# A change to a kernel

A Trainium2 kernel in raw Bass. Each change is traced through the code before it is run; then its result is given, and at the end why.

## The inputs

From the reference program:

~~~python
D_MODEL = 1024
BATCH = 1
SEQ = 1024
DEPTH = 1
DEC_BATCH = 8
DEC_SEQ = 1
PAST_LEN = 2048
PAGE_SIZE = 128
N_HEADS = 8
N_KV_HEADS = 2
GQA = N_HEADS // N_KV_HEADS
HEAD_DIM = 64
NSA_WIDTH = N_HEADS * HEAD_DIM
KV_WIDTH = 2 * N_KV_HEADS * HEAD_DIM
N_GATES = 3 * N_HEADS
CMP_LEN = 32
CMP_STRIDE = 16
CMP_RATIO = CMP_LEN // CMP_STRIDE
SEL_BLOCK = 64
N_SELECT = 16
WINDOW = 512
Q_BLOCK = 128
SSM_WIDTH = D_MODEL - NSA_WIDTH
SSM_GROUP = 16
SSM_GROUPS = SSM_WIDTH // SSM_GROUP
SSM_STATE = 64
MIX_WIDTH = NSA_WIDTH + SSM_WIDTH
IN_WIDTH = NSA_WIDTH + 3 * KV_WIDTH + N_GATES + SSM_WIDTH
D_FF = (D_MODEL * 11 // 4 + 127) // 128 * 128
CONV_W = 3
EPS = 1e-6
NEG = -1e30
BIG = 1e30
kernel_name = 'nsa_s5_hybrid_convffn_step'
~~~

The reference program's inputs, by name, type and shape:

~~~text
x_prompt: float32 [1, 1024, 1024]
x_sample: float32 [8, 1, 1024]
cache_kv_cmp: float32 [1, 160, 128, 2, 2, 64]
cache_kv_sel: float32 [1, 160, 128, 2, 2, 64]
cache_kv_win: float32 [1, 8, 512, 2, 2, 64]
state_ssm_re: float32 [1, 8, 32, 64]
state_ssm_im: float32 [1, 8, 32, 64]
state_ffn_conv: float32 [1, 8, 2, 5632]
page_table: int32 [8, 16]
norm_mix: float32 [1, 1024]
w_in: float32 [1, 1024, 1816]
pe_cmp: float32 [1, 2, 32, 64]
w_cmp: float32 [1, 2, 32, 64, 64]
ssm_a_re: float32 [1, 32, 64]
ssm_a_im: float32 [1, 32, 64]
ssm_log_dt: float32 [1, 32]
ssm_b_re: float32 [1, 32, 64, 16]
ssm_b_im: float32 [1, 32, 64, 16]
ssm_c_re: float32 [1, 32, 16, 64]
ssm_c_im: float32 [1, 32, 16, 64]
ssm_d: float32 [1, 512]
w_glu: float32 [1, 512, 1024]
b_glu: float32 [1, 1024]
w_out: float32 [1, 1024, 1024]
norm_ffn: float32 [1, 1024]
w_up: float32 [1, 1024, 5632]
conv_w: float32 [1, 3, 5632]
conv_b: float32 [1, 5632]
w_down: float32 [1, 2816, 1024]
norm_final: float32 [1024]
~~~

## The kernel

This version passes the check below. Parts that the changes do not touch are left out, as marked.

~~~python
import concourse.bass as bass
from concourse import mybir
F32 = mybir.dt.float32
F32R = mybir.dt.float32r
BF16 = mybir.dt.bfloat16
I32 = mybir.dt.int32
U32 = mybir.dt.uint32
ALU = mybir.AluOpType
ACT = mybir.ActivationFunctionType
AX = mybir.AxisListType
P = 128
D_MODEL = 1024
SEQ = 1024
NB = 8
TOK = SEQ + NB
TG = TOK // 3
# ... lines 17 to 20 left out
NSAW = NH * HD
KVW = 2 * NKV * HD
NGATE = 3 * NH
SSMW = D_MODEL - NSAW
# ... lines 25 to 34 left out
G, PS, GC = 32, 64, 16
NJ = G // 2
CH = 8
NCH = SEQ // CH
# ... lines 39 to 51 left out
    def at(name, shape, dtype, offset):
        size = 4 if dtype in (F32, F32R, I32, U32) else 2
        for d in shape[1:]:
            size *= d
        assert BASE + offset + size <= nc.sbuf_usable_end, (name, offset, size)
        return nc.alloc_sbuf_tensor_at(name, shape, dtype, offset=BASE + offset), (offset + size + 31) // 32 * 32
    BASE = 16512
    k.at = at
    k.ident, o = at("ident", [P, P], F32, 0)
    k.ones, o = at("ones", [P, P], F32, o)
    k.identb, o = at("identb", [P, P], BF16, o)
    k.mask_new, o = at("mask_new", [P, P], BF16, o)
# ... lines 64 to 66 left out
    k.vcol, o = at("vcol", [P, 32], F32, o)
# ... lines 68 to 73 left out
    k.off_mix = o
    k.mixT, o = at("mixT", [P, KD, TOK], F32, o)
    k.off_u = o
    k.U, o = at("U", [P, G, CH, GC], F32, o)
    k.us, o = at("us", [NB, SSMW], F32, o)
    k.off_q = o
    k.qT, o = at("qT", [HD, NH, TOK], F32, o)
    k.off_kv = o
# ... lines 82 to 84 left out
    at = k.at
# ... lines 86 to 207 left out
    def invert(self, k, dve, before=0):
# ... lines 209 to 218 left out
        self.factor, _ = k.at(f"factor_{tag}", [P, TOK], F32, place)
# ... lines 220 to 238 left out
def stage_project(nc, k):
    at = k.at
# ... lines 241 to 296 left out
    with nc.Block() as block:
# ... lines 298 to 353 left out
        def _(pe):
            scaling.multiply(pe)
            for j, (kind, t) in enumerate(JOBS):
                bank = 4 * (j % 2)
# ... lines 358 to 403 left out
                if (kind, t) in KK_JOBS:
# ... lines 405 to 410 left out
                    for a in range(4):
                        for n in range(2):
                            for g2 in range(2):
                                half = slice(PS * g2, PS * g2 + PS)
# ... lines 415 to 418 left out
        def leave(eng, copy, half, left, after):
            for j, (kind, t) in enumerate(JOBS):
                bank = 4 * (j % 2)
# ... lines 422 to 473 left out
        def _(dve):
# ... lines 475 to 477 left out
            def tt(o, a, b, op):
# ... lines 479 to 524 left out
            def chunk_powers():
# ... lines 526 to 531 left out
                for m in (1, 2, 4):
                    a = [k.pw[:, n, 1:m + 1] for n in range(2)]
                    b = [bc(k.pw[:, n, m], 1, m) for n in range(2)]
                    tmp = [k.pw_tmp[:, n, 0:m] for n in range(2)]
# ... lines 536 to 545 left out
            def inputs():
                dve.wait_ge(formed, C_T)
                link(dve.tensor_copy(k.CT[:].rearrange("p a j c -> p (a j c)"), k.ps[:, 7, :]))
                dve.wait_ge(b_in, 64)
                dve.wait_ge(k.x_spilled, 16)
                cmul(link, dve, [k.Bb[:, n] for n in range(2)], [bc(B(2 + n), 2, GC) for n in range(2)],
                     [k.Bin[:, n] for n in range(2)], small)
            def weigh_inputs(part):
# ... lines 554 to 557 left out
                if part:
                    dve.sem_inc(bw_made, 1)
            def turns(first, last):
# ... lines 561 to 563 left out
                E = [k.E_early[:, n] for n in range(2)]
                tmp = [k.early_tmp[:, 1, NJ * PS * n:NJ * PS * (n + 1)].rearrange("p (j c) -> p j c", c=PS) for n in range(2)]
# ... lines 566 to 573 left out
                if last == 7:
                    dve.sem_inc(e_made, 1)
            def outputs(part):
# ... lines 577 to 583 left out
                if part:
                    link(dve.tensor_scalar(k.CW_early[:, 1, :, 1:], k.CW_early[:, 1, :, 1:], -1.0, None, ALU.mult))
                    dve.sem_inc(cw_made, 1)
# ... lines 587 to 628 left out
def plan_early(nc, k):
    at = k.at
    def kept(name, parts, width):
        return nc.dram_tensor(name, (parts, width), F32, kind="Internal").ap()
# ... lines 633 to 641 left out
    k.Bb, _ = at("Bb", [P, 2, NJ, GC], F32, tail)
    k.CT, _ = at("CT", [P, 2, NJ, GC], F32, tail + 2048)
    k.dd, _ = at("dd", [GC, G, GC], F32, tail + 4096)
    k.pw_tmp, _ = at("pw_tmp", [P, 2, 4, NJ], F32, tail + 6144)
# ... lines 646 to 655 left out
    k.Bw, _ = at("Bw", [P, 2, NJ, CH, GC], F32, 9216)
    k.early_tmp, _ = at("early_tmp", [P, 2, NJ * P], F32, 9216 + 16384)
    k.CW_early, _ = at("CW_early", [P, 2, NJ, CH + 1, GC], F32, 9216)
    k.bt_stage, _ = at("bt_stage", [P, 2, 512], F32, 9216 + 18432)
    k.kk_stage, _ = at("kk_stage", [GC, 8, P], F32, 9216 + 18432)
    k.w_c, _ = at("w_c", [P, 2, SUB // 2, 2, HD], F32, 9216 + 24576)
    k.uc_early, _ = at("uc_early", [P, G, NCH], F32, 9216)
    k.Cin, _ = at("Cin", [GC, 2, G, PS], F32, k.off_u)
    k.E_early, _ = at("E_early", [P, 2, NJ, NCH], F32, k.off_u)
# ... lines 665 to 671 left out
def stage_compress(nc, k):
    at = k.at
    k.tile, _ = at("tile", [P, 2, SUB, 2 * NKV, HD], F32, k.off_mix)
# ... lines 675 to 697 left out
    with nc.Block() as block:
        @block.sync
        def _(sp):
            for x in range(2):
                for h in range(NKV):
                    sp.dma_start(k.tile[NSUBP:NP_ROWS, 0, :, 2 * x + h, :],
                                 k.dram["pe_cmp"][0, x].rearrange("(r s) d -> r s d", r=2)).then_inc(prompt_in, 16)
            sp.wait_ge(*k.cmp_rows_stored)
            sp.dma_start(k.tile[0:NSUBP, 0].rearrange("n s c d -> n (s c d)"),
                         k.dram["p_kv_cmp"][0, 0].rearrange("(n s) x h d -> n (s x h d)", s=SUB)).then_inc(prompt_in, 16)
# ... lines 708 to 781 left out
        def _(act):
# ... lines 783 to 787 left out
            def shift(j, n):
# ... lines 789 to 791 left out
                act.activation(k.late[:, j % 2, :, :, 0:n],
                               k.ps[HD:P, 4 + 2 * (j % 2):6 + 2 * (j % 2), 0:2 * P].rearrange("p h (x n) -> p h x n", x=2)[:, :, :, 0:n],
                               ACT.Copy).then_inc(shifted, 1)
# ... lines 795 to 817 left out
def stage_attend(nc, k):
    at = k.at
# ... lines 820 to 824 left out
    k.kT, _ = at("kT", [P, 2, NKV, SEQ], F32R, k.off_mix)
    k.oacc, _ = at("oacc", [P, NT, NSAW], F32, k.off_mix + 4 * TOK * 4)
# ... lines 827 to 831 left out
    k.part, o = at("part", [P, GQA, HD], F32, o)
# ... lines 833 to 840 left out
    k.k_up, _ = at("k_up", [P, 4, 4 * P], F32R, o - 8192)
# ... lines 842 to 936 left out
        sel, win, _ = blocks_of(i)
# ... lines 938 to 989 left out
    for u, (step, _) in enumerate(FEEDS):
# ... lines 991 to 1018 left out
    with nc.Block() as block:
        @block.sync
        def _(sp):
# ... lines 1022 to 1033 left out
            sp.dma_start(k.BT[:].rearrange("p n j q -> p (n j q)"), k.bt_kept).then_inc(k.bt_back, 16)
            sp.dma_start(k.E[:].rearrange("p n j c -> p (n j c)"), k.e_kept).then_inc(k.e_back, 16)
            sp.wait_ge(s_valued, order_of["p value", 1, FILLS - 1, 1] + 1)
            sp.dma_start(k.uc[:].rearrange("p g n -> p (g n)"), k.u_kept).then_inc(k.u_back, 16)
        @block.tensor
        def _(pe):
# ... lines 1040 to 1066 left out
            for step in ORDER:
                kind, g, *rest = step
                i, kvh = GROUPS[min(g, len(GROUPS) - 1)]
                if kind == "look":
                    br, h0, nh, b_lo, b_hi = rest
# ... lines 1072 to 1094 left out
                elif kind == "turn":
                    pe.wait_ge(reduced, looks)
                    wait_bank(pe, looks)
                    pe.transpose(k.ps[0:ROWS, look_bank(looks), 0:P], k.top[:, g % 2].rearrange("p b h -> p (b h)"),
                                 k.ident[:]).then_inc(looked, 1)
# ... lines 1100 to 1222 left out
                elif kind == "o turn":
                    to_turn(step)
                    pe.wait_ge(s_weighed, order_of["o keep", g] + 1)
                    pe.transpose(k.ps[:, TURN, 0:P], k.o_row[:], k.ident[:]).then_inc(s_turned, 1)
        @block.scalar
        def _(act):
            act.activation(k.glog[:, 0:NT], k.kv[:, 0:NT, 3 * KVW:], ACT.Exp, scale=-1.0)
            act.activation(k.glog[0:NB, NT], k.kv[0:NB, NT, 3 * KVW:], ACT.Exp, scale=-1.0).then_inc(gated, 1)
            for c in range(4):
                act.wait_ge(k_turned, c + 1)
                act.activation(k.k_up[:, c], k.ps[:, c, :], ACT.Copy).then_inc(k_upper, 1)
                act.wait_ge(k_upper, c + 1)
                for kvh in range(NKV):
                    act.activation(k.kT[0:HD, c // 2, kvh, 4 * P * (c % 2):4 * P * (c % 2 + 1)], k.k_up[HD * kvh:HD * (kvh + 1), c],
                                   ACT.Copy).then_inc(k_split, 1)
            act.wait_ge(v_turned, 1)
            act.wait_ge(v_set, 1)
            act.activation(k.vc1[:, :, 0:HD], k.ps[:, 6, 0:P].rearrange("p (h d) -> p h d", h=NKV), ACT.Copy).then_inc(v_kept, 1)
            act.wait_ge(k.u_spilled, 16)
            act.activation(k.knT[:].rearrange("p a b -> p (a b)"), k.ps[:, 6, 2 * P:2 * P + 2 * NB], ACT.Copy).then_inc(v_kept, 1)
            def upper(g):
                if g >= 2:
                    act.wait_ge(scored, scores_to(g - 2, CMP))
                for half in range(2):
                    act.activation(k.q_up[HD * half:HD * half + HD, g % 2], q_of(g), ACT.Copy).then_inc(q_upper, 1)
            scores = values = 0
            for step in ORDER:
# ... lines 1250 to 1262 left out
                elif kind == "vc keep":
                    act.wait_ge(s_turned, order_of["vc turn", g] + 1)
                    act.activation(k.vcs[0:NCMP].rearrange("p b r -> p (b r)"), k.ps[0:NCMP, TURN, :], ACT.Copy).then_inc(s_kept, 1)
                elif kind == "key keep":
# ... lines 1267 to 1270 left out
                    act.activation(k.keyT[:, bb], k.ps[:, TURN, :], ACT.Copy).then_inc(s_kept, 1)
# ... lines 1272 to 1277 left out
                elif kind == "p keep":
# ... lines 1279 to 1282 left out
                    act.activation(k.pT[:].rearrange("p a r -> p (a r)"), k.ps[:, TURN, :], ACT.Copy).then_inc(s_kept, 1)
                elif kind == "new keep":
                    act.wait_ge(s_turned, order_of["new turn", g] + 1)
                    act.activation(k.dT[:].rearrange("b a r -> b (a r)"), k.ps[0:NB, TURN, 0:2 * P], ACT.Copy).then_inc(s_kept, 1)
# ... lines 1287 to 1378 left out
        def _(dve):
# ... lines 1380 to 1398 left out
            dve.sem_inc(gated, 1)
            link(dve.tensor_scalar(k.gates[:, 0, 0::3], k.gates[:, 0, 0::3], k.seen_cmp[:, 0:1], None, ALU.mult))
            for c in range(4):
                dve.wait_ge(k_upper, c + 1)
                for kvh in range(NKV):
                    rows = slice(HD * kvh, HD * (kvh + 1))
                    dve.tensor_tensor(k.kT[HD:P, c // 2, kvh, 4 * P * (c % 2):4 * P * (c % 2 + 1)], k.ps[rows, c, :],
                                      k.k_up[rows, c].bitcast(F32), ALU.subtract).then_inc(k_split, 1)
# ... lines 1407 to 1419 left out
            dve.tensor_tensor(k.kc[HD:P, :, 0:HD], kcp, k.kc[0:HD, :, 0:HD].bitcast(F32), ALU.subtract).then_inc(kc_split, 1)
# ... lines 1421 to 1431 left out
            for step in ORDER:
                kind, g, *rest = step
                i, kvh = GROUPS[min(g, len(GROUPS) - 1)]
                if kind == "look":
                    br, h0, nh, b_lo, b_hi = rest
# ... lines 1437 to 1443 left out
                elif kind == "merge":
# ... lines 1445 to 1447 left out
                    else:
                        dve.sem_inc(reduced, 1)
# ... lines 1450 to 1460 left out
                elif kind == "out":
# ... lines 1462 to 1475 left out
                    if br == SEL:
                        dve.sem_inc(added, 2)
                    else:
                        dve.tensor_tensor(acc, k.part[:], acc, ALU.add).then_inc(added, 2)
# ... lines 1480 to 1511 left out
                elif kind == "score keep":
                    f, = rest
                    dve.wait_ge(s_scored, order_of["key score", g, f] + 1)
                    if f < FILLS - 1:
                        dve.tensor_tensor(k.sbuf[:, 4 * P * f:4 * P * (f + 1)].rearrange("r (s a b) -> r s a b", s=4, b=4),
                                          k.ps[:, ROW, :].rearrange("r (s a b) -> r s a b", s=4, b=4),
                                          bc(bc(k.imp[:, 3, 0:NSEL - 1], 1, 4), 3, 4), ALU.add).then_inc(s_taken, 1)
# ... lines 1519 to 1532 left out
                elif kind == "o keep":
# ... lines 1534 to 1536 left out
                    dve.sem_inc(s_weighed, 1)
# ... lines 1538 to 1545 left out
def stage_turn_attention(nc, k):
# ... lines 1547 to 1549 left out
    with nc.Block() as block:
        @block.tensor
        def _(pe):
            for i in range(NT):
                for a in range(4):
                    mm = pe.transpose(k.ps[:, i, a * P:a * P + P], k.oacc[:, i, a * P:a * P + P], k.ident[:])
                mm.then_inc(turned, 1)
        @block.scalar
        def _(act):
            for i in range(0, NT, 2):
                act.wait_ge(turned, i + 1)
                act.activation(k.mixT[:, 0:4, i * P:i * P + P], k.ps[:, i, :].rearrange("p (a q) -> p a q", a=4), ACT.Copy)
        @block.vector
        def _(dve):
            for i in range(1, NT, 2):
                dve.wait_ge(turned, i + 1)
                dve.tensor_copy(k.mixT[:, 0:4, i * P:i * P + P], k.ps[:, i, :].rearrange("p (a q) -> p a q", a=4))
            dve.tensor_copy(k.mixT[:, 0:4, SEQ:TOK], k.osT[:])
def cmul(link, dve, out, a, b, tmp, conj=False):
    link(dve.tensor_tensor(tmp[0], a[0], b[0], ALU.mult))
    link(dve.tensor_tensor(tmp[1], a[1], b[1], ALU.mult))
    link(dve.tensor_tensor(out[0], tmp[0], tmp[1], ALU.add if conj else ALU.subtract))
    link(dve.tensor_tensor(tmp[0], a[0], b[1], ALU.mult))
    link(dve.tensor_tensor(tmp[1], a[1], b[0], ALU.mult))
    link(dve.tensor_tensor(out[1], tmp[0], tmp[1], ALU.subtract if conj else ALU.add))
def plan_ssm(nc, k):
    at = k.at
    k.BT, o = at("BT", [P, 2, NJ, P], F32, k.off_q)
    k.E, o = at("E", [P, 2, NJ, NCH], F32, o)
    k.uc, _ = at("uc", [P, G, NCH], F32, k.off_u)
    k.CW, o = at("CW", [P, 2, NJ, CH + 1, GC], F32, k.off_kv)
    k.TZ, o = at("TZ", [P, G, P], F32, o)
    k.off_tt = o
    k.tt, o = at("tt", [P, 2, NJ, NCH], F32, o)
    k.off_decay = o
    k.decay, o = at("decay", [P, NJ, NCH], F32, o)
    k.off_z = o
    k.Z, _ = at("Z", [P, 2, NJ, NCH], F32, o)
    k.H, o = at("H", [P, 2, NJ, NCH + 1], F32, o)
    k.PB, o = at("PB", [P, 9, NJ], F32, o)
    k.h0, o = at("h0", [P, 2, NB * NJ], F32, o)
    k.h1, o = at("h1", [P, 2, NJ * NB], F32, o)
    k.usT, o = at("usT", [GC, G, NB], F32, o)
# ... lines 1593 to 1608 stand in the diff
    cw_back = nc.alloc_semaphore("cw_back")
    pb_back = nc.alloc_semaphore("pb_back")
    h_in = nc.alloc_semaphore("h_in")
    k0_in = nc.alloc_semaphore("k0_in")
    w_in = nc.alloc_semaphore("w_glu_in")
    us_turned = nc.alloc_semaphore("us_turned")
    us_kept = nc.alloc_semaphore("us_kept")
    h_turned = nc.alloc_semaphore("h_turned")
# ... lines 1617 to 1622 stand in the diff
    h_made = nc.alloc_semaphore("h_made")
    ends_made = nc.alloc_semaphore("ends_made")
    ends_turned = nc.alloc_semaphore("ends_turned")
    ends_kept = nc.alloc_semaphore("ends_kept")
    ssm_out = nc.alloc_semaphore("ssm_out")
    ys_ready = nc.alloc_semaphore("ys_ready")
    ys_kept = nc.alloc_semaphore("ys_kept")
    y_ready = nc.alloc_semaphore("y_ready")
    y_kept = nc.alloc_semaphore("yt_kept")
# ... lines 1632 to 1642 stand in the diff
        def _(sp):
            sp.dma_start(k.PB[:].rearrange("p a j -> p (a j)"), k.pb_kept).then_inc(pb_back, 16)
            for n, h in enumerate((k.dram["state_ssm_re"], k.dram["state_ssm_im"])):
                sp.dma_start(k.hrow[:, n], h[0].rearrange("b (j g) p -> (b j) (g p)", g=2)).then_inc(h_in, 16)
            kk = k.kk_kept.rearrange("c (g q) -> c g q", q=P)
            sp.dma_start(k.K0[:], kk[:, :, 0:GC]).then_inc(k0_in, 16)
            sp.dma_start(k.CW[:].rearrange("p n j s c -> p (n j s c)"), k.cw_kept).then_inc(cw_back, 16)
            sp.wait_ge(zeroed, 1)
            for s in range(CH):
# ... lines 1652 to 1658 stand in the diff
                mm = pe.transpose(k.ps[0:GC, 0, g * NB:g * NB + NB], k.us[:, g * GC:g * GC + GC], k.ident[0:NB, 0:NB])
            mm.then_inc(us_turned, 1)
            pe.wait_ge(h_in, 32)
            for n in range(2):
                mm = pe.transpose(k.ps[:, 1, n * P:n * P + P], k.hrow[:, n], k.ident[:])
            mm.then_inc(h_turned, 1)
            pe.wait_ge(k.bt_back, 16)
            pe.wait_ge(k.u_back, 16)
            pe.wait_ge(us_kept, 1)
            pe.wait_ge(h_kept, 1)
            for n in range(2):
                for j in range(NJ):
                    for g2 in range(2):
                        mm = pe.matmul(k.ps[PS * g2:PS * g2 + PS, 4 * n + j // 4, j % 4 * P:j % 4 * P + P],
                                       k.BT[:, n, j, PS * g2:PS * g2 + PS], k.uc[:, 2 * j + g2, :], start=True, stop=True)
            mm.then_inc(bu, 1)
            pe.wait_ge(s_read, 1)
            for n in range(2):
# ... lines 1677 to 1705 stand in the diff
                    for g2 in range(2):
                        half = slice(PS * g2, PS * g2 + PS)
                        mm = pe.matmul(k.ps[:, 2 * (j // 4) + g2, j % 4 * P:j % 4 * P + P], k.H[half, n, j, 0:NCH],
                                       k.CW[half, n, j, 1:].rearrange("p s c -> p (s c)"), start=False,
# ... lines 1710 to 1743 stand in the diff
            pool.wait_ge(pb_back, 16)
# ... lines 1745 to 1750 stand in the diff
            act.activation(k.usT[:].rearrange("c g b -> c (g b)"), k.ps[0:GC, 0, 0:G * NB], ACT.Copy).then_inc(us_kept, 1)
# ... lines 1752 to 1762 stand in the diff
                for g2 in range(2):
                    for a in range(4):
# ... lines 1765 to 1787 stand in the diff
            link = Link(dve, st_link)
            dve.wait_ge(k.e_back, 16)
            E = [k.E[:, n] for n in range(2)]
            tmp = [k.tt[:, n] for n in range(2)]
# ... lines 1792 to 1813 stand in the diff
            h0 = [k.h0[:, n].rearrange("p (b j) -> p b j", j=NJ) for n in range(2)]
            A = [bc(k.PB[:, n], 1, NB) for n in range(2)]
            h1 = [k.h1[:, n].rearrange("p (b j) -> p b j", j=NJ) for n in range(2)]
            t2 = [k.decay[:, n].rearrange("p (b j) -> p b j", j=NJ) for n in range(2)]
            cmul(link, dve, h1, A, h0, t2)
            for n in range(2):
                link(dve.tensor_tensor(k.ends[:, 0, n].rearrange("p (b j) -> p b j", j=NJ), h1[n],
# ... lines 1821 to 1833 stand in the diff
def stage_w_out(nc, k):
    at = k.at
    k.mix_rest, _ = at("mix_rest", [P, KD, TOK], F32R, k.off_mix)
    k.mix_up, o = at("mix_up", [P, KD, TOK], F32R, k.off_u)
    k.w_out_sb, o = at("w_out_sb", [P, KD, D_MODEL], F32, o)
    k.wo_split, o = at("wo_split", [P, 2, 2, KD, P], F32R, o)
    k.sq_ffn, o = at("sq_ffn", [P, 2, TOK], F32, o)
    mean = Mean(nc, "ffn")
    w_in = nc.alloc_semaphore("w_out_in")
    m_upper = nc.alloc_semaphore("m_upper")
    m_split = nc.alloc_semaphore("m_split")
    w_upper = nc.alloc_semaphore("wo_upper")
    w_rest = nc.alloc_semaphore("wo_rest")
    product = nc.alloc_semaphore("o_product")
    added = nc.alloc_semaphore("o_added")
    def columns(d):
        return k.w_out_sb[:, :, d * P:d * P + P]
    with nc.Block() as block:
        @block.sync
        def _(sp):
            for q in range(4):
                sp.dma_start(k.w_out_sb[:, :, 2 * P * q:2 * P * (q + 1)],
                             k.dram["w_out"][0].rearrange("(a p) n -> p a n", p=P)[:, :, 2 * P * q:2 * P * (q + 1)]).then_inc(w_in, 16)
                sp.wait_ge(w_in, 16 * (q + 1))
        @block.tensor
        def _(pe):
            for d in range(KD):
# ... lines 1861 to 1864 left out
                for a in range(KD):
                    if d == 0:
                        pe.wait_ge(m_split, a + 1)
                    for m, (wn, x) in enumerate(((0, k.mix_up), (0, k.mix_rest), (1, k.mix_up))):
                        for c in range(3):
                            mm = pe.matmul(k.ps[:, 4 * (d % 2) + c, 0:TG], k.wo_split[:, d % 2, wn, a, :],
                                           x[:, a, c * TG:c * TG + TG], start=(a == 0 and m == 0), stop=(a == KD - 1 and m == 2))
# ... lines 1872 to 1876 left out
        def _(act):
            def upper(d):
                act.wait_ge(w_in, 16 * (d // 2 + 1))
                if d >= 2:
                    act.wait_ge(product, d - 1)
                act.activation(k.wo_split[:, d % 2, 0], columns(d), ACT.Copy).then_inc(w_upper, 1)
            for a in range(KD):
                act.activation(k.mix_up[:, a], k.mixT[:, a], ACT.Copy).then_inc(m_upper, 1)
# ... lines 1885 to 1893 left out
        def _(pool):
            for d in range(KD):
                pool.wait_ge(w_upper, d + 1)
                pool.tensor_tensor(k.wo_split[:, d % 2, 1], columns(d), k.wo_split[:, d % 2, 0].bitcast(F32), ALU.subtract
                                   ).then_inc(w_rest, 1)
        @block.vector
        def _(dve):
            for a in range(KD):
                dve.wait_ge(m_upper, a + 1)
                dve.tensor_tensor(k.mix_rest[:, a], k.mixT[:, a], k.mix_up[:, a].bitcast(F32), ALU.subtract).then_inc(m_split, 1)
            dve.wait_ge(k.x_back, 16)
            for d in range(KD):
                dve.wait_ge(product, d + 1)
                x = k.xT[:, d].rearrange("p (c t) -> p c t", c=3)
                dve.tensor_tensor(x, k.ps[:, 4 * (d % 2):4 * (d % 2) + 3, 0:TG], x, ALU.add).then_inc(added, 1)
            mean.gather(k, dve)
def plan_ffn(nc, k):
    at = k.at
    k.h_rest, _ = at("h_rest", [P, KD, TOK], F32R, k.off_mix)
# ... lines 1913 to 1922 left out
    k.hist_row, _ = at("hist_row", [2 * NB, 2 * DFF], F32, o)
# ... lines 1924 to 1927 left out
def stage_ffn(nc, k):
# ... lines 1929 to 1968 left out
    with nc.Block() as block:
# ... lines 1970 to 1991 left out
        def _(pe):
# ... lines 1993 to 2010 left out
            def down(d):
                bank = (4, 0, 4, 0, 0, 4, 0, 4)[d]
                product(bank, lambda n: k.wd_split[:, n, d, :], lambda n: k.gated[:, n], True, True).then_inc(down_done, 1)
# ... lines 2014 to 2067 left out
        def _(act):
            act.dma_start(k.hist_row[:], k.dram["state_ffn_conv"][0].rearrange("b r n -> (b r) n")).then_inc(hist_in, 16)
            act.dma_start(k.dram["s_ffn_conv"][0, :, 0], k.dram["state_ffn_conv"][0, :, 1]).then_inc(hist_out, 16)
            act.dma_start(k.gain_row[:], k.dram["norm_final"].partition_broadcast(P)).then_inc(hist_out, 16)
            def upper(f, z, loaded):
                act.wait_ge(loaded, f * 16 + 16)
                act.activation(k.w_split[:, z, 0], k.w_raw[:, z], ACT.Copy).then_inc(w_upper, 1)
# ... lines 2075 to 2077 left out
            for a in range(KD):
                act.wait_ge(scaling.normed, a + 1)
                act.activation(k.h_up[:, a], k.mixT[:, a], ACT.Copy).then_inc(h_upper, 1)
# ... lines 2081 to 2084 left out
            def leave(f, z):
                act.wait_ge(up_done, f * 2 + (z + 1))
                src = k.ps[:, 4 * z:4 * z + 3, 0:TG]
                act.activation(k.hu[:, z, 2:].rearrange("p (c t) -> p c t", c=3), src, ACT.Copy).then_inc(left, 1)
# ... lines 2089 to 2091 left out
            def body(f, first, last):
# ... lines 2093 to 2104 left out
                act.activation(k.gated[:, 0], k.cv[:, 1], ACT.Copy).then_inc(gated_upper, 1)
# ... lines 2106 to 2108 left out
                act.activation(k.wd_split[:, 0], k.wd_raw[:], ACT.Copy).then_inc(w_upper, 1)
            steps(act, body)
            for n in range(NL):
                act.wait_ge(turned, n + 2)
                act.activation(k.last_row[:, 4 * P * n:4 * P * (n + 1)], k.ps[0:NB + 2, 3 + 4 * (n % 2), :], ACT.Copy).then_inc(kept, 1)
            act.wait_ge(kept, NL + 2)
            act.dma_start(k.dram["p_ffn_conv"][0, 0], k.last_row[0:2, :]).then_inc(out, 16)
            act.dma_start(k.dram["s_ffn_conv"][0, :, 1], k.last_row[2:, :]).then_inc(out, 16)
# ... lines 2117 to 2121 left out
        def _(pool):
            def rest(z):
                pool.tensor_tensor(k.w_split[:, z, 1], k.w_raw[:, z], k.w_split[:, z, 0].bitcast(F32), ALU.subtract).then_inc(w_rest, 1)
            def note(f, z):
                pool.wait_ge(left, f * 2 + (z + 1))
                pool.tensor_copy(k.last[:, at_step(f + z * NF), :].rearrange("p f t -> p (f t)"),
                                 k.hu[:, z, SEQ:TOK + 2]).then_inc(noted, 1)
# ... lines 2129 to 2131 left out
            def body(f, first, last):
# ... lines 2133 to 2141 left out
                pool.tensor_tensor(k.wd_split[:, 1], k.wd_raw[:], k.wd_split[:, 0].bitcast(F32), ALU.subtract).then_inc(w_rest, 1)
            steps(pool, body)
        @block.vector
        def _(dve):
            dve.sem_inc(added, 8)
# ... lines 2147 to 2156 left out
            def add(f, d):
                bank = (4, 0, 4, 0, 0, 4, 0, 4)[d]
                dve.wait_ge(down_done, f * 8 + (d - 7))
                x = k.xT[:, d].rearrange("p (c t) -> p c t", c=3)
                dve.tensor_tensor(x, k.ps[:, bank:bank + 3, 0:TG], x, ALU.add).then_inc(added, 1)
            def convolve(f, z):
# ... lines 2163 to 2165 left out
                for n, (w, done, value) in enumerate(((w1, own, f * 2 + (z + 2)), (w0, convolved, None))):
                    dve.scalar_tensor_tensor(k.cv[:, z, 0:SEQ], k.hu[:, z, 1 - n:SEQ + 1 - n], w, k.cv[:, z, 0:SEQ],
                                             ALU.mult, ALU.add)
                    dve.scalar_tensor_tensor(k.cv[:, z, SEQ:TOK], old[:, :, 1 - n], w, k.cv[:, z, SEQ:TOK],
                                             ALU.mult, ALU.add).then_inc(done, 1)
                    if value is not None:
                        dve.wait_ge(own, value)
            def body(f, first, last):
# ... lines 2174 to 2185 left out
                dve.tensor_tensor(k.gated[:, 1], k.cv[:, 1], k.gated[:, 0].bitcast(F32), ALU.subtract).then_inc(gated_rest, 1)
# ... lines 2187 to 2190 left out
def stage_results(nc, k):
    at = k.at
    k.y_row, o = at("y_row", [P, NT, D_MODEL], F32, k.off_u)
    k.ys_row, _ = at("ys_row", [NB, D_MODEL], F32, o)
    turned = nc.alloc_semaphore("y_turned")
    kept = nc.alloc_semaphore("y_kept")
    out = nc.alloc_semaphore("y_out")
    k.stores.append((out, 16 * (NT + 1)))
    with nc.Block() as block:
        @block.tensor
        def _(pe):
            for t in range(NT + 1):
                n = P if t < NT else NB
                for half in range(2):
                    if 2 * t + half >= 8:
                        pe.wait_ge(kept, 2 * t + half - 7)
# ... lines 2207 to 2211 left out
        def _(dve):
            dve.wait_ge(k.gain_in, 32)
            for t in range(NT + 1):
                n = P if t < NT else NB
                for half in range(2):
                    dve.wait_ge(turned, 2 * t + half + 1)
                    cols = slice(512 * half, 512 * half + 512)
                    dve.scalar_tensor_tensor(k.y_row[:, t, cols] if t < NT else k.ys_row[:, cols], k.ps[0:n, (2 * t + half) % 8, :],
                                             k.stat[0:n, 3, t:t + 1], k.gain_row[0:n, cols], ALU.mult, ALU.mult).then_inc(kept, 1)
        @block.sync
        def _(sp):
            for t in range(NT):
                sp.wait_ge(kept, 2 * t + 2)
                sp.dma_start(k.dram["y_prompt"][0, t * P:t * P + P, :], k.y_row[:, t]).then_inc(out, 16)
            sp.wait_ge(kept, 2 * NT + 2)
            sp.dma_start(k.dram["y_sample"].rearrange("b s d -> (b s) d"), k.ys_row[:]).then_inc(out, 16)
def build(nc, k, upto=99):
    k.ps = nc.alloc_psum_tensor("ps", [P, 8, 512], F32)
# ... lines 2230 to 2257 left out
def kernel(**inputs):
# ... lines 2259 to 2265 left out
    k.dram = {}
    for name in INPUTS:
        a = _np.ascontiguousarray(inputs[name])
        arrays[f"in_{name}"] = a
        k.dram[name] = nc.dram_tensor(f"in_{name}", a.shape, _mybir.dt.from_np(a.dtype), kind="ExternalInput").ap()
    for name, shape in OUTPUTS.items():
        k.dram[name] = nc.dram_tensor(f"out_{name}", shape, _mybir.dt.float32, kind="ExternalOutput").ap()
# ... lines 2273 to 2275 left out
~~~

## The check

Each version is built for the chip and then run in the instruction-level simulator with its race detector on. The run must end, and the outputs must be finite and agree with the reference within bounds. A version can fail by a data race, a semaphore race, a deadlock, NaN or inf, wrong values, a read of memory that it has not written, or a refusal by the build. The simulator fills memory that was never written with NaN and refuses most reads of bytes that still belong to an earlier tile.

## Change 1, to the kernel above

~~~diff
--- before.py
+++ after.py
@@ -1593,16 +1593,21 @@
     k.K0, o = at("K0", [GC, G, GC], F32, o)
     k.hrow, o = at("hrow", [P, 2, P], F32, o)
     k.ends, o = at("ends", [P, 3, 2, P], F32, o)
+    k.ysT, o = at("ysT", [P, 4, NB], F32, o)
     k.bt_back = nc.alloc_semaphore("bt_back")
     k.e_back = nc.alloc_semaphore("e_back")
     k.u_back = nc.alloc_semaphore("u_back")
 def stage_ssm(nc, k):
     at = k.at
     k.Y, _ = at("Y", [P, CH, SSMW], F32, k.off_tt)
-    k.w_glu_sb, o = at("w_glu_sb", [P, 4, 2 * SSMW], F32, k.off_q)
-    k.gT, _ = at("gT", [P, 4, TOK], F32, o)
+    k.w_glu_sb, o = at("w_glu_sb", [P, 4, 2, SSMW], F32, k.off_q)
+    k.w_glu_rest, _ = at("w_glu_rest", [P, 4, 2, SSMW], F32R, k.off_q)
+    k.w_glu_up, _ = at("w_glu_up", [P, 4, 2, SSMW], F32R, k.off_u)
+    k.g_up, _ = at("g_up", [P, 4, TOK], F32R, o)
+    k.g_rest, _ = at("g_rest", [P, 4, TOK], F32R, k.off_kv)
     k.ys, _ = at("ys", [NB, SSMW], F32, k.off_u + 16384)
     k.sig, _ = at("sig", [P, 2, TOK], F32, k.off_z)
+    k.half, _ = at("half", [P, 2, 2 * TOK], F32, k.off_mix + 4 * TOK * 4)
     k.x_back = nc.alloc_semaphore("x_back")
     zeroed = nc.alloc_semaphore("tz_zeroed")
     tz_in = nc.alloc_semaphore("tz_in")
@@ -1617,6 +1622,16 @@
     h_kept = nc.alloc_semaphore("h_kept")
     bu = nc.alloc_semaphore("bu")
     s_read = nc.alloc_semaphore("s_read")
+    z_half = nc.alloc_semaphore("z_half")
+    z_made = nc.alloc_semaphore("z_made")
+    scanned = nc.alloc_semaphore("scanned")
+    h_half = nc.alloc_semaphore("h_half")
+    tz_done = nc.alloc_semaphore("tz_done")
+    ys_turned = nc.alloc_semaphore("ys_turned")
+    ysT_kept = nc.alloc_semaphore("ysT_kept")
+    ysT_rest = nc.alloc_semaphore("ysT_rest")
+    wg_upper = nc.alloc_semaphore("wg_upper")
+    wg_rest = nc.alloc_semaphore("wg_rest")
     bus = nc.alloc_semaphore("bus")
     bus_read = nc.alloc_semaphore("bus_read")
     decayed = nc.alloc_semaphore("decayed")
@@ -1632,11 +1647,17 @@
     g_turned = nc.alloc_semaphore("g_turned")
     g_act = nc.alloc_semaphore("g_act")
     g_dve = nc.alloc_semaphore("g_dve")
+    g_split = nc.alloc_semaphore("g_split")
+    glu_gate = nc.alloc_semaphore("glu_gate")
     glu = nc.alloc_semaphore("glu")
     sigm = nc.alloc_semaphore("sigm")
     glu_out = nc.alloc_semaphore("glu_out")
     k.stores.append((ssm_out, 64))
     st_link = nc.alloc_semaphore("st_link")
+    def in_g(g, x, half):
+        return g[:, x, 0:SEQ].rearrange("p (n t) -> p n t", t=CH)[:, :, 4 * half:4 * half + 4]
+    def out_g(x, half):
+        return k.ps[:, 2 * (x % 2) + half, :].rearrange("p (t n) -> p n t", t=4)
     nc.clear_and_free_semaphores(k.attend_sems)
     with nc.Block() as block:
         @block.sync
@@ -1652,7 +1673,8 @@
                 sp.dma_start(k.TZ[GC * s:GC * s + GC, :, (CH - 1 - s) * GC:], kk[:, :, 0:(s + 1) * GC]).then_inc(tz_in, 16)
             sp.dma_start(k.xT[:].rearrange("p a t -> p (a t)"), k.x_kept).then_inc(k.x_back, 16)
             sp.wait_ge(bus, 1)
-            sp.dma_start(k.w_glu_sb[:], k.dram["w_glu"][0].rearrange("(a p) n -> p a n", p=P)).then_inc(w_in, 16)
+            sp.dma_start(k.w_glu_sb[:].rearrange("p a z n -> p a (z n)"), k.dram["w_glu"][0].rearrange("(a p) n -> p a n", p=P)
+                         ).then_inc(w_in, 16)
         @block.tensor
         def _(pe):
             for g in range(G):
@@ -1677,29 +1699,44 @@
                 for j in range(NJ):
                     for g2 in range(2):
                         c = (n * NJ + j) * NB
-                        mm = pe.matmul(k.ps[PS * g2:PS * g2 + PS, 0, c:c + NB], k.BT[0:GC, n, j, PS * g2:PS * g2 + PS],
+                        mm = pe.matmul(k.ps[PS * g2:PS * g2 + PS, 4, c:c + NB], k.BT[0:GC, n, j, PS * g2:PS * g2 + PS],
                                        k.usT[:, 2 * j + g2, :], start=True, stop=True)
             mm.then_inc(bus, 1)
             pe.wait_ge(cw_back, 16)
             pe.wait_ge(k0_in, 16)
             for j in range(NJ):
                 for g2 in range(2):
-                    pe.matmul(k.ps[0:NB, 2 + g2, j * GC:j * GC + GC], k.usT[:, 2 * j + g2, :], k.K0[:, 2 * j + g2, :],
+                    pe.matmul(k.ps[0:NB, 5 + g2, j * GC:j * GC + GC], k.usT[:, 2 * j + g2, :], k.K0[:, 2 * j + g2, :],
                               start=True, stop=False)
                 for n in range(2):
                     for g2 in range(2):
                         half = slice(PS * g2, PS * g2 + PS)
-                        mm = pe.matmul(k.ps[0:NB, 2 + g2, j * GC:j * GC + GC], k.h0[half, n, j::NJ], k.CW[half, n, j, 1],
+                        mm = pe.matmul(k.ps[0:NB, 5 + g2, j * GC:j * GC + GC], k.h0[half, n, j::NJ], k.CW[half, n, j, 1],
                                        start=False, stop=(n == 1))
             mm.then_inc(ys_ready, 1)
             pe.wait_ge(tz_in, 16 * CH)
+            pe.wait_ge(s_read, 2)
             pe.wait_ge(bus_read, 1)
+            def open_bank(bank):
+                pe.matmul(k.ps[:, bank, :], k.identb[:], k.mask_new[:, 0:1].broadcast_to([P, 512]), start=True, stop=False)
+            def inputs(g):
+                return pe.matmul(k.ps[:, 2 * (g // 8) + g % 2, g // 2 % 4 * P:g // 2 % 4 * P + P], k.uc[:, g, :], k.TZ[:, g, :],
+                                 start=False, stop=False)
+            for bank in range(4):
+                open_bank(bank)
+            for g in range(G // 2):
+                inputs(g)
             pe.wait_ge(ys_kept, 2)
-            for bank in range(8):
-                pe.matmul(k.ps[:, bank, :], k.identb[:], k.mask_new[:, 0:1].broadcast_to([P, 512]), start=True, stop=False)
-            for g in range(G):
-                pe.matmul(k.ps[:, 2 * (g // 8) + g % 2, g // 2 % 4 * P:g // 2 % 4 * P + P], k.uc[:, g, :], k.TZ[:, g, :],
-                          start=False, stop=False)
+            for a in range(4):
+                mm = pe.transpose(k.ps[:, 7, a * NB:a * NB + NB], k.ys[:, a * P:a * P + P], k.ident[0:NB, 0:NB])
+            mm.then_inc(ys_turned, 1)
+            for bank in range(4, 7):
+                open_bank(bank)
+            pe.wait_ge(ysT_kept, 1)
+            open_bank(7)
+            for g in range(G // 2, G):
+                mm = inputs(g)
+            mm.then_inc(tz_done, 1)
             for n in range(2):
                 pe.wait_ge(h_made, n + 1)
                 for j in range(NJ):
@@ -1710,34 +1747,34 @@
                                        stop=(n == 1 and j % 4 == 3))
                     if n and j % 4 == 3:
                         mm.then_inc(y_ready, 1)
-            pe.wait_ge(y_kept, 8)
-            for t in range(CH):
-                for a in range(4):
-                    mm = pe.transpose(k.ps[:, t, a * P:a * P + P], k.Y[:, t, a * P:a * P + P], k.ident[:])
+            for x in range(4):
+                pe.wait_ge(y_kept, 2 * (x + 1))
+                if x >= 2:
+                    pe.wait_ge(g_split, 2 * (x - 1))
+                for t in range(CH):
+                    mm = pe.transpose(k.ps[:, 2 * (x % 2) + t // 4, t % 4 * P:t % 4 * P + P], k.Y[:, t, x * P:x * P + P], k.ident[:])
                 mm.then_inc(g_turned, 1)
-            pe.wait_ge(g_act, 1)
-            for a in range(4):
-                mm = pe.transpose(k.ps[:, 0, a * NB:a * NB + NB], k.ys[:, a * P:a * P + P], k.ident[0:NB, 0:NB])
-            mm.then_inc(g_turned, 1)
-            pe.wait_ge(ends_made, 1)
-            pe.wait_ge(g_dve, 2)
-            for n in range(2):
-                pe.transpose(k.ps[0:NJ, 3, n * P:n * P + P], k.ends[:, 2, n, 0:NJ], k.ident[:])
-            for n in range(2):
-                mm = pe.transpose(k.ps[:, 3, (2 + n) * P:(3 + n) * P], k.ends[:, 0, n, :], k.ident[:])
-            mm.then_inc(ends_turned, 1)
-            pe.wait_ge(w_in, 16)
-            pe.wait_ge(g_act, 4)
-            pe.wait_ge(g_dve, 5)
+            pe.wait_ge(ysT_rest, 1)
             for b in range(4):
-                if b:
-                    pe.wait_ge(glu_out, b)
-                for z in range(2):
+                pe.wait_ge(wg_rest, b + 1)
+                for z in (1, 0):
+                    if b:
+                        pe.wait_ge(sigm if z else glu_out, b)
                     for a in range(4):
-                        for c in range(3):
-                            mm = pe.matmul(k.ps[:, 4 * z + c, 0:TG], k.w_glu_sb[:, a, z * SSMW + b * P:z * SSMW + (b + 1) * P],
-                                           k.gT[:, a, c * TG:c * TG + TG], start=(a == 0), stop=(a == 3))
-                mm.then_inc(glu, 1)
+                        if b == 0 and z == 1:
+                            pe.wait_ge(g_split, 2 * (a + 1))
+                        for m, (w, x) in enumerate(((k.w_glu_up, k.g_up), (k.w_glu_up, k.g_rest), (k.w_glu_rest, k.g_up))):
+                            for c in range(3):
+                                mm = pe.matmul(k.ps[:, 4 * z + c, 0:TG], w[:, a, z, b * P:(b + 1) * P], x[:, a, c * TG:c * TG + TG],
+                                               start=(a == 0 and m == 0), stop=(a == 3 and m == 2))
+                    mm.then_inc(glu_gate if z else glu, 1)
+                if b == 0:
+                    pe.wait_ge(ends_made, 1)
+                    for n in range(2):
+                        pe.transpose(k.ps[0:NJ, 7, n * P:n * P + P], k.ends[:, 2, n, 0:NJ], k.ident[:])
+                    for n in range(2):
+                        mm = pe.transpose(k.ps[:, 7, (2 + n) * P:(3 + n) * P], k.ends[:, 0, n, :], k.ident[:])
+                    mm.then_inc(ends_turned, 1)
         @block.gpsimd
         def _(pool):
             pool.memset(k.TZ[:], 0.0).then_inc(zeroed, 1)
@@ -1745,6 +1782,24 @@
             pool.tensor_copy(k.decay[:], bc(k.PB[:, 4], 2, NCH)).then_inc(decayed, 1)
             pool.wait_ge(decayed, 1)
             pool.memset(k.decay[:, :, 0:1], 0.0).then_inc(decayed, 1)
+            flat = lambda a: a.rearrange("p j c -> p (j c)")
+            pool.wait_ge(z_half, 1)
+            pool.tensor_tensor(k.Z[:, 0], k.tt[:, 0], k.tt[:, 1], ALU.add).then_inc(z_made, 1)
+            pool.wait_ge(scanned, 1)
+            pool.tensor_tensor(k.half[:, 0, 0:NJ * NCH], flat(k.E[:, 1]), flat(k.tt[:, 1]), ALU.mult).then_inc(h_half, 1)
+            pool.tensor_tensor(k.half[:, 1, 0:NJ * NCH], flat(k.E[:, 0]), flat(k.tt[:, 1]), ALU.mult).then_inc(h_half, 1)
+            pool.wait_ge(w_in, 16)
+            pool.wait_ge(tz_done, 1)
+            for b in range(4):
+                cols = slice(b * P, (b + 1) * P)
+                pool.tensor_copy(k.w_glu_up[:, :, :, cols], k.w_glu_sb[:, :, :, cols]).then_inc(wg_upper, 1)
+                pool.wait_ge(wg_upper, b + 1)
+                pool.tensor_tensor(k.w_glu_rest[:, :, :, cols], k.w_glu_sb[:, :, :, cols], k.w_glu_up[:, :, :, cols].bitcast(F32),
+                                   ALU.subtract).then_inc(wg_rest, 1)
+                if b == 0:
+                    pool.wait_ge(ysT_kept, 2)
+                    pool.tensor_tensor(k.g_rest[:, :, SEQ:TOK], k.ysT[:], k.g_up[:, :, SEQ:TOK].bitcast(F32), ALU.subtract
+                                       ).then_inc(ysT_rest, 1)
         @block.scalar
         def _(act):
             act.wait_ge(us_turned, 1)
@@ -1752,11 +1807,13 @@
             act.wait_ge(h_turned, 1)
             act.activation(k.h0[:].rearrange("p a b -> p (a b)"), k.ps[:, 1, 0:2 * P], ACT.Copy).then_inc(h_kept, 1)
             act.wait_ge(bus, 1)
-            act.activation(k.ends[:, 1].rearrange("p n q -> p (n q)"), k.ps[:, 0, 0:2 * P], ACT.Copy).then_inc(bus_read, 1)
+            act.activation(k.ends[:, 1].rearrange("p n q -> p (n q)"), k.ps[:, 4, 0:2 * P], ACT.Copy).then_inc(bus_read, 1)
             act.wait_ge(ys_ready, 1)
             for g2 in range(2):
                 act.activation(k.ys[:].rearrange("b (j g c) -> b g j c", g=2, c=GC)[:, g2],
-                               k.ps[0:NB, 2 + g2, 0:NJ * GC].rearrange("b (j c) -> b j c", c=GC), ACT.Gelu_apprx_tanh).then_inc(ys_kept, 1)
+                               k.ps[0:NB, 5 + g2, 0:NJ * GC].rearrange("b (j c) -> b j c", c=GC), ACT.Gelu_apprx_tanh).then_inc(ys_kept, 1)
+            act.wait_ge(ys_turned, 1)
+            act.activation(k.ysT[:], k.ps[:, 7, 0:4 * NB].rearrange("p (a n) -> p a n", a=4), ACT.Copy).then_inc(ysT_kept, 1)
             Y = k.Y[:].rearrange("p t (x a g c) -> p x g a t c", x=4, a=4, g=2)
             for x in range(4):
                 act.wait_ge(y_ready, x + 1)
@@ -1765,23 +1822,29 @@
                         ins = act.activation(Y[:, x, g2, a], k.ps[:, 2 * x + g2, a * P:a * P + P].rearrange("p (t c) -> p t c", c=GC),
                                              ACT.Gelu_apprx_tanh)
                     ins.then_inc(y_kept, 1)
-            for t in range(0, CH, 2):
-                act.wait_ge(g_turned, t + 1)
-                act.activation(k.gT[:, :, t:SEQ:CH], k.ps[:, t, :].rearrange("p (a n) -> p a n", a=4), ACT.Copy).then_inc(g_act, 1)
+            act.wait_ge(ysT_kept, 1)
+            act.activation(k.g_up[:, :, SEQ:TOK], k.ysT[:], ACT.Copy).then_inc(ysT_kept, 1)
+            for x in (2, 3):
+                act.wait_ge(g_turned, x + 1)
+                for half in range(2):
+                    act.activation(in_g(k.g_up, x, half), out_g(x, half), ACT.Copy).then_inc(g_act, 1)
+            def sigmoid(b):
+                act.wait_ge(glu_gate, b + 1)
+                if b >= 2:
+                    act.wait_ge(glu_out, b - 1)
+                act.activation(k.sig[:, b % 2].rearrange("p (c t) -> p c t", c=3), k.ps[:, 4:7, 0:TG], ACT.Sigmoid,
+                               bias=k.vcol[:, 28 + b:29 + b]).then_inc(sigm, 1)
+            sigmoid(0)
             act.wait_ge(ends_turned, 1)
-            act.activation(k.ends[0:NJ, 1], k.ps[0:NJ, 3, 0:2 * P].rearrange("p (n q) -> p n q", n=2), ACT.Copy).then_inc(ends_kept, 1)
-            act.activation(k.ends[:, 2], k.ps[:, 3, 2 * P:4 * P].rearrange("p (n q) -> p n q", n=2), ACT.Copy).then_inc(ends_kept, 1)
+            act.activation(k.ends[0:NJ, 1], k.ps[0:NJ, 7, 0:2 * P].rearrange("p (n q) -> p n q", n=2), ACT.Copy).then_inc(ends_kept, 1)
+            act.activation(k.ends[:, 2], k.ps[:, 7, 2 * P:4 * P].rearrange("p (n q) -> p n q", n=2), ACT.Copy).then_inc(ends_kept, 1)
             act.wait_ge(ends_kept, 2)
             for n, out in enumerate((k.dram["p_ssm_re"], k.dram["p_ssm_im"])):
                 act.dma_start(out[0, 0].rearrange("(j g) p -> j (g p)", g=2), k.ends[0:NJ, 1, n]).then_inc(ssm_out, 16)
             for n, out in enumerate((k.dram["s_ssm_re"], k.dram["s_ssm_im"])):
                 act.dma_start(out[0].rearrange("b (j g) p -> (b j) (g p)", g=2), k.ends[:, 2, n]).then_inc(ssm_out, 16)
-            for b in range(4):
-                act.wait_ge(glu, b + 1)
-                if b >= 2:
-                    act.wait_ge(glu_out, b - 1)
-                act.activation(k.sig[:, b % 2].rearrange("p (c t) -> p c t", c=3), k.ps[:, 4:7, 0:TG], ACT.Sigmoid,
-                               bias=k.vcol[:, 28 + b:29 + b]).then_inc(sigm, 1)
+            for b in range(1, 4):
+                sigmoid(b)
             act.wait_ge(ssm_out, 64)
         @block.vector
         def _(dve):
@@ -1792,22 +1855,44 @@
             dve.wait_ge(bu, 1)
             S = [k.ps[:, 4 * n:4 * n + 4, :].rearrange("p x (a c) -> p (x a) c", c=NCH) for n in range(2)]
             Z = [k.Z[:, n] for n in range(2)]
-            cmul(link, dve, Z, E, S, tmp, conj=True)
-            dve.sem_inc(s_read, 1)
+            flat = lambda a: a.rearrange("p j c -> p (j c)")
+            half = [k.half[:, n, 0:NJ * NCH] for n in range(2)]
+            shaped = [h.rearrange("p (j c) -> p j c", c=NCH) for h in half]
+            link(dve.tensor_tensor(tmp[1], E[1], S[1], ALU.mult))
+            dve.tensor_tensor(shaped[0], E[0], S[1], ALU.mult).then_inc(s_read, 1)
+            dve.tensor_tensor(tmp[0], E[0], S[0], ALU.mult).then_inc(z_half, 1)
+            dve.tensor_tensor(shaped[1], E[1], S[0], ALU.mult).then_inc(s_read, 1)
+            dve.wait_ge(s_read, 2)
+            link(dve.tensor_tensor(Z[1], shaped[0], shaped[1], ALU.subtract))
             dve.wait_ge(decayed, 2)
-            flat = lambda a: a.rearrange("p j c -> p (j c)")
-            for n in range(2):
-                link(dve.tensor_tensor_scan(flat(tmp[n]), flat(k.decay[:]), flat(Z[n]), 0.0, ALU.mult, ALU.add))
+            dve.wait_ge(z_made, 1)
+            dve.tensor_tensor_scan(flat(tmp[1]), flat(k.decay[:]), flat(Z[1]), 0.0, ALU.mult, ALU.add).then_inc(scanned, 1)
+            link(dve.tensor_tensor_scan(flat(tmp[0]), flat(k.decay[:]), flat(Z[0]), 0.0, ALU.mult, ALU.add))
+            dve.wait_ge(scanned, 1)
             H = [k.H[:, n, :, 1:] for n in range(2)]
             link(dve.memset(k.H[:, :, :, 0:1], 0.0))
             link(dve.tensor_tensor(k.decay[:], E[0], tmp[0], ALU.mult))
-            link(dve.tensor_tensor(H[0], E[1], tmp[1], ALU.mult))
-            link(dve.tensor_tensor(H[0], k.decay[:], H[0], ALU.subtract))
-            dve.sem_inc(h_made, 1)
-            link(dve.tensor_tensor(k.decay[:], E[0], tmp[1], ALU.mult))
-            link(dve.tensor_tensor(H[1], E[1], tmp[0], ALU.mult))
-            link(dve.tensor_tensor(H[1], k.decay[:], H[1], ALU.add))
-            dve.sem_inc(h_made, 1)
+            dve.wait_ge(h_half, 1)
+            dve.tensor_tensor(H[0], k.decay[:], shaped[0], ALU.subtract).then_inc(h_made, 1)
+            dve.wait_ge(h_made, 1)
+            link(dve.tensor_tensor(k.decay[:], E[1], tmp[0], ALU.mult))
+            dve.wait_ge(h_half, 2)
+            dve.tensor_tensor(H[1], k.decay[:], shaped[1], ALU.add).then_inc(h_made, 1)
+            dve.wait_ge(h_made, 2)
+            def split(x):
+                dve.wait_ge(g_turned, x + 1)
+                if x == 0:
+                    dve.wait_ge(y_ready, 4)
+                for part in range(2):
+                    if x < 2:
+                        dve.tensor_copy(in_g(k.g_up, x, part), out_g(x, part)).then_inc(g_dve, 1)
+                        dve.wait_ge(g_dve, 2 * x + part + 1)
+                    else:
+                        dve.wait_ge(g_act, 2 * (x - 2) + part + 1)
+                    dve.tensor_tensor(in_g(k.g_rest, x, part), out_g(x, part), in_g(k.g_up, x, part).bitcast(F32), ALU.subtract
+                                      ).then_inc(g_split, 1)
+            for x in range(4):
+                split(x)
             dve.wait_ge(bus_read, 1)
             dve.wait_ge(h_kept, 1)
             dve.wait_ge(pb_back, 16)
@@ -1821,13 +1906,9 @@
                                        k.ends[:, 1, n].rearrange("p (j b) -> p b j", b=NB), ALU.add))
             link(dve.tensor_copy(k.ends[:, 2, :, 0:NJ], k.H[:, :, :, NCH]))
             dve.sem_inc(ends_made, 1)
-            for t in range(1, CH, 2):
-                dve.wait_ge(g_turned, t + 1)
-                dve.tensor_copy(k.gT[:, :, t:SEQ:CH], k.ps[:, t, :].rearrange("p (a n) -> p a n", a=4)).then_inc(g_dve, 1)
-            dve.wait_ge(g_turned, CH + 1)
-            dve.tensor_copy(k.gT[:, :, SEQ:TOK], k.ps[:, 0, 0:4 * NB].rearrange("p (a n) -> p a n", a=4)).then_inc(g_dve, 1)
             for b in range(4):
                 dve.wait_ge(sigm, b + 1)
+                dve.wait_ge(glu, b + 1)
                 dve.scalar_tensor_tensor(k.mixT[:, 4 + b].rearrange("p (c t) -> p c t", c=3), k.ps[:, 0:3, 0:TG],
                                          k.vcol[:, 24 + b:25 + b], k.sig[:, b % 2].rearrange("p (c t) -> p c t", c=3),
                                          ALU.add, ALU.mult).then_inc(glu_out, 1)
~~~

### Trace

1. The diff, in order.
- `plan_ssm` adds `ysT`, 128 bytes.
- `stage_ssm` reshapes `w_glu_sb`. It adds `w_glu_rest` (off_q), `w_glu_up` (off_u), `g_up` (off_q+16384), `g_rest` (off_kv) and `half` (off_mix+16512), with new semaphores and the helpers `in_g` and `out_g`.
- sync: the `w_glu` DMA keeps its wait on `bus`.
- tensor: bus products move to bank 4, ys products to banks 5 and 6, and input products split into g 0..15 and 16..31. The turns go per x in banks 0..3, the GLU has three products with gate z=1 first, and the ends turns move to bank 7 after b=0.
- gpsimd: half of Z, two H products, the weight split, and the sample columns of `g_rest`.
- scalar: `ysT`, `g_up` tails, x=2,3 copies, and `sigmoid(0)` ahead of the ends copies.
- vector: Z, scans and H reworked, with `split(x)` before the ends arithmetic.

2. Layout in bytes per partition. `U` is 16384 and `us` 2048, so off_q = off_u+18432. `qT` is 8*1032*4 = 33024, so off_kv = off_q+33024. `BT` fills off_q+0..16384 and `E` off_q+16384..32768. `CW` is off_kv+0..18432 and `TZ` reaches +34816. `tt` reaches +51200 and `decay` +59392. `Z` and `H` both start at off_z = off_kv+59392, because `k.Z, _` does not advance `o`. Growth is 128 bytes.

3. Z values. The removed cmul gave Z0 = E0S0+E1S1 and Z1 = E0S1-E1S0. The new lines form tmp1 = E1S1, shaped0 = E0S1, tmp0 = E0S0, shaped1 = E1S0, with Pool adding tmp0 and tmp1. Same values. `z_half` sits on tmp0, and tmp1 was linked before it. The scan over tmp1 waits on `z_made`, so Pool's reads precede the overwrite.

4. H values. H0 = E0t0 - E1t1 and H1 = E1t0 + E0t1, as before. Can Pool overwrite `half` while Z1 reads it? Pool waits on `scanned`, which follows the linked Z1. `decay` is rewritten for H1 only after `dve.wait_ge(h_made, 1)`. H overlays Z, but both scans are finished (`link` and `scanned`) before the memset.

5. PSUM, early part. S fills banks 0..3 for n=0 and 4..7 for n=1. PE passes `s_read` 1 once both S1 reads are done, then writes banks 4, 5 and 6. Banks 0..3 open after `s_read` 2. g=0 goes to bank 0, g=7 to 1, g=15 to 3, g=16 to 4 and g=31 to 7. Banks 4..6 open after `bus_read` and `ys_kept` 2, and bank 7 after `ysT_kept` 1. Each is free by then.

6. PSUM, turns. x=0 takes banks 0,1 after `y_kept` 2, and x=1 takes banks 2,3 after 4. x=2 takes 0,1 after 6 and `g_split` 2, and x=3 takes 2,3 after 8 and `g_split` 4. Banks 4..6 for z=1 were evacuated by `y_kept` 8. z=0 in banks 0..2 comes after `g_split` 8. At b=1, z=1 waits on `sigm` 1 and z=0 on `glu_out` 1. At b=3 the counts are 3 and 3. Bank 7 is free for the ends turns.

7. New overlays. `w_glu_up` covers `uc`, whose last reads carry `tz_done`, and Pool waits on it. `ys` at off_u+16384 lies just past it. `g_up` covers `E`: its first writes follow `y_ready`, which needs `h_made` 2, after `h_half` 2 and every E read. `g_rest` (16512) covers `CW`: `split(0)` waits on `y_ready` 4, and Pool's tail waits on `ysT_kept` 2, issued after ACT saw `y_ready` 4. `Y` covers `tt` under the same `h_made` order. `w_glu_rest` replaces `w_glu_sb` element by element, column block by block, after `wg_upper`. These all close.

8. Hang check. PE reaches z=1 of b=0 with `ysT_rest` 1, `wg_rest` 1 and `g_split` 8, none of which needs the GLU. ACT does `sigmoid(0)`, then waits on `ends_turned`, which PE gives after `ends_made` from DVE. DVE waits on `sigm` only after that. No cycle. Pool handles SBUF alone, so the PSUM ban is kept.

9. `sig` is `at("sig", [P, 2, TOK], F32, k.off_z)`, over `H`. `sigmoid(0)` writes `k.sig[:, 0]`, bytes off_z+0..4128. Who still reads H there? PE's H products end by `y_ready` 4. DVE also has `link(dve.tensor_copy(k.ends[:, 2, :, 0:NJ], k.H[:, :, :, NCH]))`. For n=0 its elements sit at 4*(129j+128): 512 at j=0, 1028 at j=1, 4124 at j=7. Eight of them lie inside 0..4128.

10. Is that read ordered before `sigmoid(0)`? DVE issues it after `split(3)`, after a six-operation cmul and the two `ends[:, 0]` additions, then does `dve.sem_inc(ends_made, 1)`. The removed PE code had `pe.wait_ge(ends_made, 1)` ahead of all GLU products, and ACT passed `ends_turned` before its first sigmoid. Now ACT waits for `glu_gate` 1 alone (`b >= 2` is false). PE's waits between the turns and that are the three in step 8, and its earlier ones ask DVE for nothing past `g_split` 4. `g_split` 8 comes from DVE before the cmul, `wg_rest` is from Pool, and `ysT_rest` is from Pool after ACT. The `ends_made` wait stands in `if b == 0:` after both z loops, hence after `glu_gate` has risen. No path runs from the H read to the write.

11. Could engine order close it? The Trainium skill's big-picture page says engines run their own streams and synchronize only through semaphores, and ACT and DVE are different engines. Time usually separates them at best: 36 gate matmuls against roughly nine short DVE instructions. `sigmoid(1)` writes +4128..8256, also H0, but it follows `ends_turned`. Only b=0 is open.

12. Weighing. Arithmetic, PSUM banks and the other overlays close. One pair stays unordered on every schedule: ACT's write of `sig[:, 0]` and DVE's read of `H[:, 0, :, NCH]`. Values may well come out right in time, but the race detector looks for exactly such a pair. The forecast is a data race in SBUF at off_z.

Verdict before the run: it fails with a data race (chance of passing: 6 in 100).

### Result

The version failed with a data race.

~~~text
RaceCondition: Single-core race (core 0)
WRITE(sig_8293) without proper synchronization with prior op READ(H_3279) which is DVE instruction #945, but this WRITE is only synchronized with DVE instructions through #936.
Prior Instruction I-9232 : DVE TensorCopy wait:S[st_link]>=14 out=[dt.float32@ends_3286_set+512:[[768, 128], [128, 2], [1, 16]]] in=[dt.float32@H_3279_set+128:[[4128, 128], [129, 32]]]  update:S[st_link]++1
Current Instruction I-9140 : ACT Activation wait:S[glu_gate]>=1 out=[dt.float32@sig_8293_set:[[2064, 128], [1, 1032]]] in=[dt.float32@ps_set+2048:[[4096, 128], [512, 3], [1, 344]], dt.float32@vcol_56_set+28:[[32, 128], [1, 1]], 1, 0] func=ActivationFunctionType.Sigmoid  update:S[sigm]++1
~~~

## Trying a fix

Steps 9 and 10 found it. The current write is ACT's `sigmoid(0)`; prior #945 is DVE's copy of `H[:, :, :, NCH]`. #936 ends `split(3)`; eight linked operations stand between. Copying before `split(0)` puts that read behind `g_split` 8, hence `glu_gate`, keeping the early sigmoid.

~~~diff
--- before.py
+++ after.py
@@ -1892,4 +1892,5 @@
                     dve.tensor_tensor(in_g(k.g_rest, x, part), out_g(x, part), in_g(k.g_up, x, part).bitcast(F32), ALU.subtract
                                       ).then_inc(g_split, 1)
+            link(dve.tensor_copy(k.ends[:, 2, :, 0:NJ], k.H[:, :, :, NCH]))
             for x in range(4):
                 split(x)
@@ -1905,5 +1906,4 @@
                 link(dve.tensor_tensor(k.ends[:, 0, n].rearrange("p (b j) -> p b j", j=NJ), h1[n],
                                        k.ends[:, 1, n].rearrange("p (j b) -> p b j", b=NB), ALU.add))
-            link(dve.tensor_copy(k.ends[:, 2, :, 0:NJ], k.H[:, :, :, NCH]))
             dve.sem_inc(ends_made, 1)
             for b in range(4):
~~~

The linked copy now follows `h_made` 2 and precedes every `g_split` increment, so PE's wait for 8 orders it before `glu_gate` and ACT's write. Nothing else writes `ends[:, 2]` before `ends_turned`, and `H` is final there. Counts and space stay the same, and no wait is added. What remains is a second race that the first one hid, in the later GLU rounds; the printed waits there appear to close. Chance of passing: 89 in 100.

The patched version passed the check.

The pass confirms that the moved copy closes the reported race, and the check found no second one behind it; the patched version was not run on a chip. Where the text before the run says that the move puts the read behind `g_split` 8, the order is the reverse: the read comes before every `g_split` increment, and ACT's write comes after `g_split` 8. It cures the fault with no extra wait. The early `sigmoid(0)` stays, and only the place of one DVE copy changes, now ahead of `split(0)`. Alternatively, ACT could wait for `ends_made` 1 before `sigmoid(0)`, at the price of that early start.

## Why change 1 failed

The rule is that a write into shared bytes needs a semaphore path from every earlier read of them on another engine; the Trainium skill's big-picture page says that engines synchronize only through semaphores and calls unsynced access a real hazard. Before the change, ACT passed `ends_turned` before its first sigmoid. On a chip an early sigmoid would corrupt up to eight final real states per partition, which go to `p_ssm_re`. How often is not run.

The trace in hindsight. The forecast was right, by the reported pair; steps 9 and 10 decided it, and they hold. Step 11 weighs "36 gate matmuls against roughly nine short DVE instructions". For b=0 the gate loop waits on `g_split` 2, 4, 6 and 8 in turn, so only the last a, 3*3 = 9 matmuls, is bound to follow `g_split` 8, and the comparison overstates what separates the pair. The pass of the patched version supports the closures of steps 3 to 8 under the simulator. Step 11's other point, that `sigmoid(1)` follows `ends_turned`, stands.

To carry over. When a consumer's wait moves from before a block of products to after its first part, list every buffer that the earlier-released writer overlays, and trace each remaining reader of the old tensor to the semaphore that the writer actually waits on.
